# A change to a kernel

A Trainium2 kernel in raw Bass. Each change is traced through the code before it is run; then its result is given, and at the end why.

## The inputs

From the reference program:

~~~python
D_MODEL = 1024
BATCH = 1
SEQ = 1024
DEPTH = 1
DA_HEADS = 4
DA_HEAD_DIM = 64
DA_V_DIM = 2 * DA_HEAD_DIM
GLA_HEADS = 4
GLA_DK = 64
GLA_DV = 128
GLA_GATE_RANK = 16
GLA_TAU = 16.0
GLA_CHUNK = 64
MEM_LEN = 256
XA_HEADS = 4
XA_HEAD_DIM = 128
N_BRANCH = 3
PEER_HEADS = 8
PEER_N_KEYS = 128
PEER_N_EXPERTS = PEER_N_KEYS * PEER_N_KEYS
PEER_QDIM = 256
PEER_TOPK = 16
PEER_TOKEN_BLOCK = 128
Q_BLOCK = 128
RMS_EPS = 1e-6
D_IN_PROJ = (3 * DA_HEADS * 2 * DA_HEAD_DIM + 2 * GLA_HEADS * GLA_DK + 2 * GLA_HEADS * GLA_DV + GLA_GATE_RANK + XA_HEADS * XA_HEAD_DIM + N_BRANCH * D_MODEL)
kernel_name = "hybrid_diffattn_gla_memxattn_peer"
_drawn_inputs = setup_inputs
def setup_inputs(seed: int = 0) -> dict:
    key = jax.random.key(seed)
    ks = iter(jax.random.split(key, 32))
    L, D = DEPTH, D_MODEL
    f32 = jnp.float32
    def nrm(shape, scale):
        return jax.random.normal(next(ks), shape, f32) * scale
    def gain(shape):
        return 1.0 + 0.02 * jax.random.normal(next(ks), shape, f32)
    da_w = DA_HEADS * DA_V_DIM
    gla_w = GLA_HEADS * GLA_DV
    xa_w = XA_HEADS * XA_HEAD_DIM
    return {
        'x': nrm((BATCH, SEQ, D), 1.0),
        'mem': nrm((BATCH, MEM_LEN, D), 1.0),
        'mix_norm_w': gain((L, D)),
        'w_in': nrm((L, D, D_IN_PROJ), D ** -0.5),
        'da_q_norm_w': gain((L, DA_HEAD_DIM)),
        'da_k_norm_w': gain((L, DA_HEAD_DIM)),
        'da_lambda': nrm((L, 4, DA_HEAD_DIM), 0.1),
        'da_out_norm_w': gain((L, DA_V_DIM)),
        'gla_w_gate': nrm((L, GLA_GATE_RANK, GLA_HEADS * GLA_DK), GLA_GATE_RANK ** -0.5),
        'gla_b_gate': nrm((L, GLA_HEADS * GLA_DK), 0.01),
        'gla_out_norm_w': gain((L, GLA_DV)),
        'mem_norm_w': gain((L, D)),
        'w_mem_kv': nrm((L, D, 2 * xa_w), D ** -0.5),
        'xa_q_norm_w': gain((L, XA_HEAD_DIM)),
        'xa_k_norm_w': gain((L, XA_HEAD_DIM)),
        'w_br_da': nrm((L, da_w, D), da_w ** -0.5),
        'w_br_gla': nrm((L, gla_w, D), gla_w ** -0.5),
        'w_br_xa': nrm((L, xa_w, D), xa_w ** -0.5),
        'w_out': nrm((L, D, D), D ** -0.5),
        'ffn_norm_w': gain((L, D)),
        'peer_w_q': nrm((L, D, PEER_HEADS * PEER_QDIM), D ** -0.5),
        'peer_sub_keys': nrm((L, 2, PEER_N_KEYS, PEER_QDIM // 2), (PEER_QDIM // 2) ** -0.5),
        'peer_u': nrm((L, PEER_N_EXPERTS, D), D ** -0.5),
        'peer_v': nrm((L, PEER_N_EXPERTS, D), 0.1),
    }
def setup_inputs(seed=0):
    import zlib
    import numpy as np
    out = dict(_drawn_inputs(seed))
    spreads = {}
    factors = {'mix_norm_w': 3.014,
     'da_q_norm_w': 7.815,
     'da_k_norm_w': 6.785,
     'da_out_norm_w': 49.592,
     'gla_b_gate': 21.89,
     'gla_out_norm_w': 20.088,
     'mem_norm_w': 8.0,
     'xa_q_norm_w': 8.0,
     'xa_k_norm_w': 8.0,
     'ffn_norm_w': 58.279}
    for name, (base, spread) in spreads.items():
        noise = np.random.default_rng([zlib.crc32(name.encode()), seed]).standard_normal(out[name].shape)
        drawn = base * np.exp(spread * noise) if base else spread * noise
        out[name] = jnp.asarray(drawn.astype(out[name].dtype))
    for name, factor in factors.items():
        out[name] = (out[name] * factor).astype(out[name].dtype)
    return out
~~~

## The kernel

This version passes the check below. Parts that the changes do not touch are left out, as marked.

~~~python
from contextlib import ExitStack
import numpy as np
import concourse.bass as bass
from concourse import mybir
F32 = mybir.dt.float32
U32 = mybir.dt.uint32
ALU = mybir.AluOpType
ACT = mybir.ActivationFunctionType
AX = mybir.AxisListType.X
P = 128
HP = 64
D = 1024
SEQ = 1024
KC = D // P
NT = 2
T = NT * P
STEPS = SEQ // T
EPS = 1e-6
DA_H, DA_D, DA_V = 4, 64, 128
GL_H, GL_K, GL_V, GL_R, GL_TAU = 4, 64, 128, 16, 16.0
CH = 64
SUB = 16
CLAMP = 60.0 * GL_TAU
XA_H, XA_D = 4, 128
HEADS, NKEY, TOPK = 8, 128, 16
# ... lines 26 to 28 left out
LOWEST = -3.0e38
WHOLE, SHORT = 4, 4
CAND = WHOLE * TOPK + (TOPK - WHOLE) * SHORT
# ... lines 32 to 36 left out
def constant_table():
# ... lines 38 to 42 left out
    c[:, K_IOTA:K_QS] = np.arange(TOPK)[None]
    c[:, K_QS:K_ID2] = [DA_D ** -0.5 / SLOPE[m // 2] for m in range(2 * DA_H)]
    c[:, K_ID2:K_END] = (p % HP) == np.arange(HP)[None]
    return c
def distance_table():
    dist = np.arange(SEQ)[None] - (SEQ - P) - np.arange(P)[:, None]
    return np.where(dist <= 0, dist, MASKED).astype(np.float32)
# ... lines 50 to 55 stand in the diff
    if n == 0:
        return [("XT", 0, 0), ("XT", 0, 1), ("MK", 0), ("MV", 0), ("MKT", 0), ("XT", 1, 0), ("XT", 1, 1)] + front(1)
    out = [("GG", n), ("GL", n), ("XQ", n)]
    out += [("XQT", n), ("XS", n, 0), ("XS", n, 1), ("XPT", n, 0), ("XO", n, 0), ("XPT", n, 1), ("XO", n, 1)]
    last = len(units()) - 1
# ... lines 61 to 64 left out
    out += [("WT", n, last), ("OV", n, last)]
    out += [("GQK", n), ("GV", n), ("KD", n)] + [("AT", n, t) for t in range(NT)]
    for c in range(T // CH):
        out += [("GO", n, c), ("SU", n, c)]
    out += [("GR", n), ("OT", n, 0), ("OT", n, 1)]
    for hf in range(2):
# ... lines 71 to 76 stand in the diff
    out += [("WQ", n, 3), ("SC", n, 2), ("SC", n, 3)]
    ranks = [[("R", n, t, i) for i in range(RANKS)] for t in range(NT)]
    if n < STEPS:
        f = front(n + 1)
        return out + f[:2] + ranks[0][:2] + f[2:4] + ranks[0][2:] + f[4:5] + ranks[1][:2] + f[5:] + ranks[1][2:]
    return out + ranks[0] + ranks[1]
NBANK = 3
JOBS = [job for n in range(STEPS + 1) for job in places_of(n) if job[0] != "R"]
PLACE = {job: (i % NBANK, i // NBANK) for i, job in enumerate(JOBS)}
W_BLOCKS = []
W_PARTS = {"rows": 4, "cols": 4, "two": 2}
# ... lines 88 to 92 left out
for _n in range(1, STEPS + 1):
# ... lines 94 to 98 left out
    for _hf in range(2):
        for _b in range(3):
            need("in", C_GATE + _b * D + _hf * HALF, ("GATE", _n, _hf, _b), "cols")
            need(f"br{_b}", _hf * HALF, ("BR", _n, _hf, _b), "two")
    for _nb in range(2):
        need("out", _nb * HALF, ("WO", _n, _nb), "rows")
    for _j in range(4):
        need("wq", _j * HALF, ("WQ", _n, _j), "cols")
# ... lines 107 to 115 left out
def weight_blocks(arrays):
    out = np.empty((len(W_STORED), P, W_WIDTH), np.float32)
    for (kind, at, (how, i)), b in W_STORED.items():
        w = arrays[kind].reshape(-1, P, arrays[kind].shape[1]).transpose(1, 0, 2)[:, :, at:at + HALF]
        parts = W_PARTS[how]
# ... lines 121 to 127 left out
NB = HEADS * TOPK
PAIRS = NB // 2
DIAGS, QS = 3, 4
# ... lines 131 to 133 left out
GATHERS = STEPS * NT * NB
def step_of(g):
    return g // (NT * NB) + 1
def row_buffers(g):
    n, rel = step_of(g), g % (NT * NB)
# ... lines 139 to 142 left out
def ring():
    slot, before, use, had = [], [], [], {}
    order = []
    for g in range(GATHERS):
        may = row_buffers(g)
        if g and step_of(g) == STEPS and step_of(g - 1) < STEPS:
            order = [i for i in may if i not in order] + [i for i in order if i in may]
        else:
            order = [i for i in order if i in may] + [i for i in may if i not in order]
        i = order.pop(0)
        order.append(i)
        before.append(had[i][0] if i in had else None)
# ... lines 155 to 161 left out
    return g[-1] // 2 + 1 if g else 0
SPAN = {"GQK": 14, "QT": 1, "GG": 2, "GL": 2, "XQ": 14, "XQT": 3, "XS": 3, "XPT": 3, "XO": 3, "S": 3.3, "WT": 1, "OV": 3, "GV": 16, "KD": 3,
        "AT": 5, "GO": 2, "SU": 2, "GR": 14, "OT": 3, "GATE": 15, "BR": 8, "WO": 14, "X2T": 4, "WQ": 15, "SC": 5, "XT": 2,
        "K": 14, "V": 14, "Q": 14, "KT": 1, "R": 6}
BEFORE, SINCE = {}, {}
# ... lines 167 to 173 stand in the diff
        total = sum(SPAN[p[0]] for p in places[at:end])
        count = NT * PAIRS if m + 1 < STEPS else LAST_RANK
        so_far = 0
        for p in places[at:end]:
            SINCE[p] = NT * PAIRS * m + count * so_far / total
            so_far += SPAN[p[0]]
            BEFORE[p] = NT * PAIRS * m + count * so_far / total
spread()
class Picks:
    def __init__(self, slot):
        self.slot, self.done = slot, 0
    def upto(self, job, share=1.0):
        target = int(SINCE[job] + (BEFORE[job] - SINCE[job]) * share + 0.001)
        while self.done < target:
            self.slot(self.done)
            self.done += 1
    def rest(self):
        while self.done < NT * PAIRS * STEPS:
            self.slot(self.done)
            self.done += 1
def build(nc, a):
    with ExitStack() as ctx:
# ... lines 196 to 203 left out
        iota = consts[:, K_IOTA:K_QS]
# ... lines 205 to 225 left out
        oT_xa = sb("oT_xa", [P, 4, T])
        xr = sb("xr", [P, NT, 2, D])
        idx = sb("idx", [P, NT, NB], U32)
        gw = sb("gw", [P, NT, NB])
# ... lines 230 to 241 left out
        def parts(x, *shape):
            names = "abcd"[:len(shape)]
            if len(shape) == 1:
                return x
            return x.rearrange(f"p ({' '.join(names)}) -> p {' '.join(names)}", **{c: s for c, s in zip(names[1:], shape[1:])})
# ... lines 247 to 271 left out
        oda = parts(xs[:, 0, :], NT, DA_H, DA_V)
        ogl = parts(xs[:, 1, :], NT, GL_H, GL_V)
# ... lines 274 to 282 left out
        oT = [area(4096, 4, T), area(5120, 4, T), oT_xa]
# ... lines 284 to 286 left out
        sc = area(0, NT, 4, NKEY)
        xn2 = area(3072, NT, D)
        xn2T = area(1024, KC, T)
        qp = area(3072, 2, 4 * T)
        hot = area(0, HEADS // 2, TOPK, TOPK)
        cand = area(3072, HEADS, CAND)
        bv = area(3072 + HEADS * CAND, HEADS, TOPK)
# ... lines 294 to 299 stand in the diff
        acc = ctx.enter_context(nc.psum_tensor("acc", [P, D], F32))
        bank_full = [sem(f"bank_full{i}") for i in range(NBANK)]
        bank_free = [sem(f"bank_free{i}") for i in range(NBANK)]
        consts_in = sem("consts_in")
# ... lines 304 to 336 left out
        sm_arg = sem("sm_arg")
        sm_exp = sem("sm_exp")
        route_done = sem("route_done")
        landed = [sem(f"landed{i}") for i in range(ROWS + EXTRA)]
        x2_out = [sem(f"x2_out{t}") for t in range(NT)]
# ... lines 342 to 388 left out
        def _(sp):
            for t in range(NT):
                sp.dma_start(xs[:, t, :], mem_tiles[t]).then_inc(x_in[t], 16)
            for dst, src in CONST_LOADS:
                sp.dma_start(dst, src).then_inc(consts_in, 16)
            loaded = [0]
            def load_blocks(last_job):
                end = max(i for i, block in enumerate(W_BLOCKS) if block[2] == last_job) + 1
                for i in range(loaded[0], end):
                    kind, col, job, (how, part) = W_BLOCKS[i]
                    if i >= W_SLOTS:
                        _, _, was, (was_how, was_part) = W_BLOCKS[i - W_SLOTS]
                        if was_part + 1 == W_PARTS[was_how]:
                            sp.wait_ge(*filled(was))
                        else:
                            sp.wait_ge(w_part_used, W_EARLY.index((was, was_part)) + 1)
                    dst = W[:, i % W_SLOTS, :]
                    sp.dma_start(dst, a["w_blocks"][W_STORED[kind, col, (how, part)]]).then_inc(w_in[i % W_SLOTS], 16)
                loaded[0] = end
            def load_x(n):
                for t in range(NT):
                    sp.dma_start(xs[:, t, :], x_tiles[NT * (n - 1) + t]).then_inc(x_in[t], 16)
            def load_xr(n, t):
                if n > 1:
                    sp.wait_ge(dot_done, NT * NB * (n - 2) + NB * (t + 1))
                sp.wait_ge(x2_out[t], 16 * n)
                for j in range(2):
                    for h in range(2):
                        sp.dma_start(xr[HP * h:HP * (h + 1), t, j, :], x2_halves[NT * (n - 1) + t, j]).then_inc(xr_in[t], 16)
            load_blocks(("MV", 0))
            sp.wait_ge(*filled(("XT", 0, 1)))
            load_x(1)
            load_blocks(("Q", 1))
            sp.wait_ge(*evacuated(("MKT", 0)))
            sp.wait_ge(*evacuated(("MV", 0)))
            sp.dma_start(a["memory"], memory(0)[0]).then_inc(memory_out, 16)
            load_blocks(("XQ", 1))
            sp.dma_start(dist, a["dist"]).then_inc(dist_in, 16)
            for n in range(1, STEPS + 1):
                load_blocks(("GATE", n, 0, 0))
                sp.wait_ge(*filled(("OT", n, 1)))
                load_x(n)
                load_blocks(("WO", n, 0))
                sp.wait_ge(merged_ready, n)
                sp.dma_start(w_ffn, a["ffn_w"].partition_broadcast(P)).then_inc(w_ffn_in, 16)
                load_blocks(("WO", n, 1))
                sp.wait_ge(*evacuated(("WO", n, 1)))
                for t in range(NT):
                    sp.dma_start(y_tiles[NT * (n - 1) + t], xs[:, t, :]).then_inc(x1_out, 16)
                load_blocks(("WQ", n, 0))
                for t in range(NT):
                    sp.wait_ge(xn2_ready, NT * (n - 1) + t + 1)
                    sp.dma_start(x2_tiles[NT * (n - 1) + t], xn2[:, t, :]).then_inc(x2_out[t], 16)
                if n < STEPS:
                    sp.wait_ge(x1_out, 16 * NT * n)
                    load_x(n + 1)
                load_xr(n, 0)
                load_blocks(("WQ", n, 3))
                if n < STEPS:
                    sp.wait_ge(*filled(("XT", n + 1, 1)))
                    sp.wait_ge(memory_out, 16)
                    sp.dma_start(memory(n + 1)[0], a["memory"]).then_inc(memory_in, 16)
                    load_blocks(("Q", n + 1))
# ... lines 452 to 458 stand in the diff
        def _(pool):
            def gather(g):
                if SLOT_BEFORE[g] is not None:
                    pool.wait_ge(rows_added, SLOT_BEFORE[g] // 2 + 1)
                at = g % (NT * NB)
                pool.indirect_dma_start(rows[SLOT[g]], None, a["peer_uv"],
                                        bass.IndirectOffsetOnAxis(ap=idx[:, at // NB, at % NB:at % NB + 1], axis=0)).then_inc(landed[SLOT[g]], 16)
# ... lines 466 to 473 left out
                pool.wait_ge(y_ready, g + 1)
                pool.dma_start(y_tiles[g], fin[:, :]).then_inc(y_out, 16)
            pool.wait_ge(memory_out, 16)
            for n in range(1, STEPS + 1):
# ... lines 478 to 486 stand in the diff
                        if k == ROWS and n + t == 1:
                            x1_back(n, t)
                        gather(first + k)
            store(STEPS, 1)
        @block.tensor
        def _(pe):
# ... lines 493 to 516 left out
            def turn(job, blocks, after):
                picks.upto(job)
                ps, full = claim(pe, job)
                for w in after:
# ... lines 521 to 524 left out
            def turn_x(n):
                for t in range(NT):
                    turn(("XT", n, t), [xs[:, t, k * P:(k + 1) * P] for k in range(KC)], [(xhat_ready, NT * n + t + 1)])
            def project_front(n):
                pe.wait_ge(*evacuated(("XT", n, 1)))
# ... lines 530 to 576 left out
            def diff_attention(n):
                us = units()
                def scores(u):
                    t, h = us[u]
                    cols = (NT * (n - 1) + t + 1) * P
                    for m in range(2):
                        picks.upto(("S", n, u, m))
                        ps, full = claim(pe, ("S", n, u, m))
                        if u == 0 and m == 0:
                            pe.wait_ge(*evacuated(("QT", n, 1)))
                            pe.wait_ge(*evacuated(("KT", n, 1)))
                        rows = slice(DA_D * m, DA_D * (m + 1))
                        for c in range(0, cols, HALF):
                            w = min(HALF, cols - c)
                            mm = pe.matmul(ps[:, c:c + w], qT[rows, h, t * P:(t + 1) * P], kv[rows, c // P:(c + w) // P, 0, h * P:(h + 1) * P], start=True, stop=True)
                        mm.then_inc(full, 1)
# ... lines 593 to 608 left out
            def gla(n):
# ... lines 610 to 625 left out
                for c in range(T // CH):
                    t, c2 = c // 2, c % 2
                    tok = slice(CH * c2, CH * (c2 + 1))
# ... lines 629 to 645 left out
                    for h in range(GL_H):
                        rows = slice(GL_K * (h % 2), GL_K * (h % 2 + 1))
                        mm = pe.matmul(ps[rows, (h // 2) * GL_V:(h // 2 + 1) * GL_V], kdT[tok, t, h // 2, GL_K * (h % 2):GL_K * (h % 2 + 1)],
                                       gv[tok, t, h * GL_V:(h + 1) * GL_V], start=True, stop=True)
# ... lines 650 to 674 left out
            def route(n):
                for t in range(NT):
                    turn(("X2T", n, t), [xn2[:, t, k * P:(k + 1) * P] for k in range(KC)], [(xn2_ready, NT * (n - 1) + t + 1)])
                def score(j):
                    picks.upto(("SC", n, j))
                    ps, full = claim(pe, ("SC", n, j))
                    pe.wait_ge(*evacuated(("WQ", n, j)))
                    for t in range(NT):
                        for i in range(4):
                            mm = pe.matmul(ps[:, (4 * t + i) * NKEY:(4 * t + i + 1) * NKEY], qp[:, j % 2, i * T + t * P:i * T + (t + 1) * P],
                                           keysT[:, i % 2, :], start=True, stop=True)
                    mm.then_inc(full, 1)
# ... lines 687 to 697 stand in the diff
                pe.wait_ge(diag_ready, c + 1)
                for h in range(2):
                    for j in range(2):
                        v = rows[SLOT[2 * c + j]]
                        mm = pe.matmul(acc[HP * j:HP * (j + 1), h * HALF:(h + 1) * HALF], diag[:, c % DIAGS, j, :], v[:, D + h * HALF:D + (h + 1) * HALF],
                                       start=c % PAIRS == 0, stop=c % PAIRS == PAIRS - 1)
                mm.then_inc(rows_added, 1)
            def slot(c):
                if c % (NT * PAIRS):
                    add(c - 1)
            def catch_up(n):
                add(NT * PAIRS * n - 1)
            picks = Picks(slot)
            pe.wait_ge(consts_in, N_CONST)
            for n in range(STEPS + 1):
                if n == 0:
                    turn_x(0)
                    pe.wait_ge(*evacuated(("XT", n, 1)))
# ... lines 716 to 718 left out
                    turn_x(1)
                    project_front(1)
                    continue
# ... lines 722 to 729 left out
            picks.upto(("R", n, 0, RANKS - 1))
# ... lines 731 to 734 left out
        def _(act):
            own = [0]
            def after(ins):
                own[0] += 1
                ins.then_inc(act_own, 1)
                act.wait_ge(act_own, own[0])
            def copy(job, dst, *shape):
                picks.upto(job)
                act.wait_ge(*filled(job))
                act.activation(dst, view(job, *shape), ACT.Copy).then_inc(free_sem(job), 1)
            def norm_rows(ready, squares):
                for t in range(NT):
                    act.wait_ge(*ready[t])
                    after(act.activation(squares, xs[:, t, :], ACT.Square, accum_out=st2[:, t:t + 1]))
                act.activation(st2[:, 2:4], st2[:, 0:2], ACT.Sqrt, scale=1.0 / D, bias=eps[:, 0:1]).then_inc(norm_sq, 1)
            def norm_heads(no, job, src, ready, groups, width, squares=sq):
# ... lines 751 to 756 left out
                act.activation(hs[:, 1, 0:groups], hs[:, 0, 0:groups], ACT.Sqrt, scale=1.0 / width, bias=eps[:, 0:1]).then_inc(hn_rt, 1)
            def square_x(n):
                if n:
                    act.wait_ge(*filled(("MV", 0) if n == 1 else ("GATE", n - 1, 1, 2)))
                norm_rows([(x_in[t], 16 * max(2 * n, 1)) for t in range(NT)], xnT[:, 0:4, :].rearrange("p a b -> p (a b)"))
            def scale_x(n):
                act.wait_ge(norm_rs, n + 1)
                for t in range(NT):
                    act.activation(xs[:, t, :], xs[:, t, :], ACT.Copy, scale=st2[:, 4 + t:5 + t]).then_inc(xhat_ready, 1)
            def project_front(n):
                norm_heads(norm_no("K", n), ("K", n), view(("K", n), 1024), filled(("K", n)), 16, DA_D, sq_front)
                g = NT * (n - 1)
# ... lines 769 to 781 stand in the diff
                if n > 1:
                    picks.upto(("R", n - 1, 1, RANKS - 1))
            def project(n):
                picks.upto(("GG", n))
                act.wait_ge(*filled(("GG", n)))
# ... lines 787 to 789 left out
                for hp in range(2):
                    ins = act.activation(gb[:, hp, :], view(("GL", n), 2, T)[:, hp, :], ACT.Identity, bias=b_gate[:, hp:hp + 1])
                ins.then_inc(free_sem(("GL", n)), 1)
                act.wait_ge(*evacuated(("GL", n)))
                ln = soft.rearrange("p a b -> p (a b)")
                after(act.activation(ln, gb.rearrange("p a b -> p (a b)"), ACT.Abs))
                after(act.activation(ln, ln, ACT.Exp, scale=-1.0))
                act.activation(ln, ln, ACT.Ln, bias=1.0).then_inc(gla_ln, 1)
                norm_heads(norm_no("XQ", n), ("XQ", n), view(("XQ", n), 1024), filled(("XQ", n)), 8, XA_D)
            def gla_prepare(n):
# ... lines 800 to 802 left out
                act.activation(a1, gb.rearrange("p a b -> p (a b)"), ACT.Exp, scale=1.0 / GL_TAU)
                a2 = gqt.rearrange("p a b -> p (a b)")
                act.activation(a2, a2, ACT.Exp, scale=1.0 / GL_TAU)
                a3 = gkt.rearrange("p a b c -> p (a b c)")
                act.activation(a3, a3, ACT.Exp, scale=1.0 / GL_TAU)
                a4 = gkd.rearrange("p a b -> p (a b)")
                act.activation(a4, a4, ACT.Exp, scale=1.0 / GL_TAU)
                picks.upto(("GQK", n), 0.8)
                last = gb.rearrange("p a (c s) -> p (a c) s", s=CH)[:, :, CH - 1]
                act.activation(gebl[:, :], last, ACT.Exp, scale=1.0 / GL_TAU).then_inc(gla_exps, 1)
                copy(("GQK", n), gqk.rearrange("p a b -> p (a b)"), 1024)
            def memory_attention(n):
                copy(("XQT", n), xqT.rearrange("p a b -> p (a b)"), 1024)
                for t in range(NT):
# ... lines 817 to 822 left out
                    for h in range(XA_H):
                        ins = act.activation(px[:, h, :], view(job, XA_H, T)[:, h, :], ACT.Exp, scale=XA_D ** -0.5,
                                             bias=small[:, 4 + h:5 + h], accum_out=small[:, 8 + h:9 + h])
                    ins.then_inc(free_sem(job), 1)
                    copy(("XPT", n, t), pxT.rearrange("p a b c -> p (a b c)"), 1024)
                    copy(("XO", n, t), oT[2][:, :, t * P:(t + 1) * P], 4, P)
            def diff_attention(n):
# ... lines 830 to 845 left out
                def evacuate(u):
                    t, h = us[u]
                    cols = (NT * (n - 1) + t + 1) * P
                    copy(("WT", n, u), wT[:, 0:cols], cols)
# ... lines 850 to 854 left out
            def gla(n):
                norm_heads(norm_no("DA", n), ("GV", n), oda[:, :, :, :].rearrange("p a b c -> p (a b c)"), evacuated(("OV", n, 7)), 8, DA_V)
                copy(("GV", n), gv.rearrange("p a b -> p (a b)"), 1024)
                copy(("KD", n), kdT.rearrange("p a b c -> p (a b c)"), 512)
                for c in range(T // CH):
                    t, c2 = c // 2, c % 2
                    tok = slice(CH * c2, CH * (c2 + 1))
# ... lines 862 to 864 left out
                    act.activation(ogl[tok, t, :, :].rearrange("p a b -> p (a b)"), view(job, 512)[tok, :], ACT.Copy).then_inc(free_sem(job), 1)
            def merge(n):
# ... lines 867 to 871 left out
                copy(("OT", n, 0), oT[0].rearrange("p a b -> p (a b)"), 1024)
                copy(("OT", n, 1), oT[1].rearrange("p a b -> p (a b)"), 1024)
# ... lines 874 to 880 left out
            def route(n):
                picks.upto(("WO", n, 1))
                norm_rows([evacuated(("WO", n, 1))] * NT, xn2[:, 0, :])
                for t in range(NT):
                    copy(("X2T", n, t), xn2T[:, :, t * P:(t + 1) * P], KC, P)
                def scores(j):
# ... lines 887 to 892 stand in the diff
                    if j < 2:
                        act.wait_ge(x2_out[j], 16 * n)
                    copy(("WQ", n, j), qp[:, j % 2, :], 1024)
                    if j:
                        scores(j - 1)
# ... lines 898 to 906 stand in the diff
                act.activation(acts[:, c % QS, :], dots[:, c % QS, :], ACT.Gelu).then_inc(gelu_done, 1)
            def slot(c):
                if (c + 1) % (NT * PAIRS):
                    gelu(c + 1)
            picks = Picks(slot)
            act.wait_ge(const_ready, 1)
            act.activation(lam[:, 2:4], lam[:, 0:2], ACT.Exp).then_inc(lam_exp, 1)
            for n in range(STEPS + 1):
                if n == 0:
                    square_x(0)
                    scale_x(0)
                    norm_heads(1, ("MK", 0), view(("MK", 0), 1024), filled(("MK", 0)), 8, XA_D)
                    copy(("MV", 0), memory(0)[2].rearrange("p a b -> p (a b)"), 1024)
                    copy(("MKT", 0), memory(0)[1].rearrange("p a b -> p (a b)"), 1024)
                    square_x(1)
                    scale_x(1)
                    project_front(1)
                    continue
# ... lines 925 to 934 left out
            picks.upto(("R", STEPS, 0, RANKS - 1))
            gelu(NT * PAIRS * (STEPS - 1))
# ... lines 937 to 939 left out
        def _(dve):
            own = [0]
            def after(ins):
                own[0] += 1
                ins.then_inc(dve_own, 1)
                dve.wait_ge(dve_own, own[0])
            def flat(x):
                names = "abcd"[:len(x.shape) - 1]
                return x.rearrange(f"p {' '.join(names)} -> p ({' '.join(names)})")
            def wide(x, *shape):
                return x.broadcast_to([x.shape[0], *shape])
            def norm_rows(no):
                dve.wait_ge(norm_sq, no)
                ins = dve.reciprocal(st2[:, 4:6], st2[:, 2:4])
                return ins
            def norm_heads(no, src, dst, groups, width, weight, release=None, squares=sq):
# ... lines 956 to 958 left out
                dve.tensor_reduce(hs[:, 0, 0:groups], squares.rearrange("p (g d) -> p g d", d=width), AX, ALU.add).then_inc(hn_ss, 1)
                dve.wait_ge(hn_rt, no)
                after(dve.reciprocal(hs[:, 2, 0:groups], hs[:, 1, 0:groups]))
                ins = dve.tensor_tensor(dst, src, wide(hs[:, 2, 0:groups].unsqueeze(2), groups, width), ALU.mult)
                if release is not None:
                    ins.then_inc(free_sem(release), 1)
# ... lines 965 to 967 left out
                dve.tensor_tensor(weight[0](dst), weight[0](dst), weight[1], ALU.mult).then_inc(hn_done, 1)
# ... lines 969 to 974 left out
            def take_x(n):
                for t in range(NT):
# ... lines 977 to 979 left out
                    dve.tensor_tensor(xnT[:, :, t * P:(t + 1) * P], view(job, KC, P), wide(w_cols[:, min(n, 1), :].unsqueeze(2), KC, P),
                                      ALU.mult).then_inc(free_sem(job), 1)
# ... lines 982 to 989 left out
            def project(n):
# ... lines 991 to 993 left out
                for hp in range(2):
                    ins = dve.tensor_tensor_scan(gb[:, hp, :], reset, soft[:, hp, :], 0.0, ALU.mult, ALU.add)
# ... lines 996 to 998 left out
            def gla_prepare(n):
# ... lines 1000 to 1014 left out
                dve.tensor_scalar(flat(gkt), flat(gkt), CLAMP, None, ALU.min).then_inc(gla_args, 1)
# ... lines 1016 to 1026 left out
                dve.tensor_tensor(flat(gkd), flat(gkd), flat(gqk[:, 2:4, :]), ALU.mult).then_inc(gla_ops, 1)
            def memory_attention(n):
                for t in range(NT):
# ... lines 1030 to 1033 left out
                    dve.tensor_scalar(small[:, 4:8], small[:, 0:4], -XA_D ** -0.5, None, ALU.mult).then_inc(xmax_ready, 1)
# ... lines 1035 to 1038 left out
                    dve.tensor_tensor(px, px, wide(small[:, 8:12].unsqueeze(2), XA_H, T), ALU.mult).then_inc(px_ready, 1)
            def diff_attention(n):
                us = units()
                dve.wait_ge(dist_in, 16 * n)
                def maxima(u):
# ... lines 1044 to 1046 left out
                    for m in range(2):
# ... lines 1048 to 1054 left out
                        dve.tensor_scalar(small[:, 14 + i:15 + i], small[:, 22 + i:23 + i], -SLOPE[h], None, ALU.mult).then_inc(smax_ready, 1)
                def combine(u):
# ... lines 1057 to 1064 left out
                    dve.scalar_tensor_tensor(w, w, small[:, z:z + 1], p1[:, 0:cols], ALU.mult, ALU.add).then_inc(wgt_ready, 1)
# ... lines 1066 to 1077 left out
            def gla(n):
# ... lines 1079 to 1083 left out
                for t in range(NT):
# ... lines 1085 to 1088 left out
                    for c2 in range(2):
                        tok = slice(CH * c2, CH * (c2 + 1))
                        ins = dve.tensor_tensor(at_s[tok, t, c2, :, :].rearrange("p (hp two) s -> p two hp s", two=2), ps[tok, :, :, :],
                                                tri[tok, :].unsqueeze(1).unsqueeze(1).broadcast_to([CH, 2, 2, CH]), ALU.mult)
                    ins.then_inc(free_sem(job), 1)
                for c in range(T // CH):
# ... lines 1095 to 1097 left out
                    for h in range(GL_H):
                        i = 4 * (h // 2) + c
                        rows = slice(GL_K * (h % 2), GL_K * (h % 2 + 1))
                        ins = dve.scalar_tensor_tensor(state[rows, h, :], state[rows, h, :], gebl[rows, i:i + 1], view(job, 2, GL_V)[rows, h // 2, :],
                                                       ALU.mult, ALU.add)
                    ins.then_inc(free_sem(job), 1)
                    dve.wait_ge(*evacuated(job))
            def merge(n):
# ... lines 1106 to 1109 left out
                dve.tensor_tensor(g2, view(job, 1024), g2, ALU.mult).then_inc(free_sem(job), 1)
                dve.wait_ge(*evacuated(job))
                g3 = gr.rearrange("p t (h d) -> p (t h) d", d=GL_V)
                dve.tensor_tensor(g3, g3, wide(w_glo[:, :].unsqueeze(1), 8, GL_V), ALU.mult).then_inc(gr_ready, 1)
# ... lines 1114 to 1116 left out
                for hf in range(2):
                    m = flat(merged[:, 4 * hf:4 * hf + 4, :])
                    for b in range(3):
# ... lines 1120 to 1124 left out
                        dve.tensor_tensor(m if b == 0 else flat(tmp), view(job, 1024), flat(sg), ALU.mult).then_inc(free_sem(job), 1)
                        dve.wait_ge(*evacuated(job))
                        if b:
                            ins = dve.tensor_tensor(m, m, flat(tmp), ALU.add)
                            if (hf, b) == (1, 2):
                                ins.then_inc(merged_ready, 1)
                            else:
                                after(ins)
                for t in range(NT):
                    dve.wait_ge(x_in[t], 16 * (2 * n + 1))
                for nb in range(2):
# ... lines 1136 to 1139 left out
                    dve.tensor_tensor(x, view(job, NT, HALF), x, ALU.add).then_inc(free_sem(job), 1)
            def top16(values, best, where, between=()):
                for step in range(2):
                    s = slice(8 * step, 8 * step + 8)
                    for v, b in zip(values, best):
                        ins = dve.max(b[:, s], v)
                    after(ins)
                    for v, b, w in zip(values, best, where):
                        ins = dve.max_index(w[:, s], b[:, s], v)
                    after(ins)
                    if between:
                        picks.upto(*between[step])
                    if step == 0:
                        for v, b in zip(values, best):
                            ins = dve.match_replace(v, b[:, s], v, LOWEST)
                        after(ins)
            def route(n):
                picks.upto(("WO", n, 1))
                after(norm_rows(2 * n + 1))
                dve.wait_ge(w_ffn_in, 16 * n)
                for t in range(NT):
                    dve.scalar_tensor_tensor(xn2[:, t, :], xs[:, t, :], st2[:, 4 + t:5 + t], w_ffn, ALU.mult, ALU.mult).then_inc(xn2_ready, 1)
                order = [("WQ", n, 2), ("WQ", n, 3), ("SC", n, 3), ("K", n + 1)]
                for j in range(4):
                    if n < STEPS and j == 1:
                        norm_rows(2 * n + 2).then_inc(norm_rs, 1)
                    if n < STEPS and j == 2:
                        take_x(n + 1)
                    picks.upto(("SC", n, j))
# ... lines 1169 to 1242 stand in the diff
                    g = 2 * c + j
                    u = rows[SLOT[g]][:, 0:D]
                    dve.wait_ge(landed[SLOT[g]], 16 * SLOT_USE[g])
                    dve.tensor_tensor_reduce(out=u, in0=u, in1=xr[:, t, j, :], scale=1.0, scalar=0.0, op0=ALU.mult, op1=ALU.add,
                                             accum_out=dots[:, c % QS, j:j + 1]).then_inc(dot_done, 1)
            def weigh(c):
# ... lines 1249 to 1251 left out
                at = 2 * (c % PAIRS)
                for j in range(2):
                    ins = dve.tensor_scalar(diag[:, c % DIAGS, j, :], ident2, acts[:, c % QS, j:j + 1],
                                            gw[:, c // PAIRS % NT, at + j:at + j + 1], ALU.mult, ALU.mult)
                ins.then_inc(diag_ready, 1)
            def begin(n):
                dve.wait_ge(xr_in[0], 64 * n)
                dot(NT * PAIRS * (n - 1))
            def slot(c):
                n, rel = c // (NT * PAIRS) + 1, c % (NT * PAIRS)
                if rel == PAIRS + 1:
                    finish(n, 0)
                weigh(c)
                if rel + 1 == PAIRS:
                    dve.wait_ge(xr_in[1], 64 * n)
                if rel + 1 < NT * PAIRS:
                    dot(c + 1)
            def finish(n, t):
                g = NT * (n - 1) + t
                dve.wait_ge(fin_in, 16 * (g + 1))
                dve.wait_ge(rows_added, (g + 1) * PAIRS)
                dve.tensor_tensor(fin[:, :], acc[:, :], fin[:, :], ALU.add).then_inc(y_ready, 1)
# ... lines 1274 to 1277 left out
            dve.tensor_tensor(w_qs[:, :, :], wide(w_q64[:, :].unsqueeze(1), 2 * DA_H, DA_D), wide(qscale.unsqueeze(2), 2 * DA_H, DA_D), ALU.mult)
            dve.tensor_scalar(w_dao[:, :], w_dao[:, :], 1.0 - LAM_INIT, None, ALU.mult)
            for i in range(2):
                x, z = lam_in[:, 2 * i * DA_D:(2 * i + 1) * DA_D], lam_in[:, (2 * i + 1) * DA_D:(2 * i + 2) * DA_D]
                ins = dve.tensor_tensor_reduce(out=x, in0=x, in1=z, scale=1.0, scalar=0.0, op0=ALU.mult, op1=ALU.add, accum_out=lam[:, i:i + 1])
            ins.then_inc(const_ready, 1)
# ... lines 1284 to 1338 left out
~~~

## The check

Each version is built for the chip and then run in the instruction-level simulator with its race detector on. The run must end, and the outputs must be finite and agree with the reference within bounds. A version can fail by a data race, a semaphore race, a deadlock, NaN or inf, wrong values, a read of memory that it has not written, or a refusal by the build. The simulator fills memory that was never written with NaN and refuses most reads of bytes that still belong to an earlier tile. The race detector takes semaphore waits and drains, with what follows from them, as order. Queue order serves between TensorE's matmuls and transposes, except in the row-tile case below; on another engine it does not order a compute instruction's write after an earlier compute instruction's read, whatever the distance. It also counts as data races, when nothing orders them, two engines on one PSUM bank and 32-partition quadrant, reads included; two matmuls from different row tiles of one tiling mode into one bank and quadrant; and two Pool instructions in which different Q7 cores both read or both write the same 16 partitions, the cores being counted from each operand's start partition. A wait on an engine's compute instruction covers its earlier compute instructions. Most reads of SBUF or PSUM bytes last written under another tensor's name are refused, padding included.

## Change 1, to the kernel above

~~~diff
--- before.py
+++ after.py
@@ -50,6 +50,12 @@
 def units():
     return [(t, h) for t in range(NT) for h in range(DA_H)]
 RANKS = 6
+ROUNDS = HEADS // 2
+FIRST_PICK = ("R", 1, 0, 2 * 2)
+def routed(n, t, j=ROUNDS - 1):
+    if n == 1:
+        return ROUNDS + 1 if t else j + 1
+    return ROUNDS + 1 + NT * (n - 2) + t + 1
 def front(n):
     return [("K", n), ("V", n), ("KT", n, 0), ("KT", n, 1), ("Q", n), ("QT", n, 0), ("QT", n, 1)]
 def places_of(n):
@@ -71,6 +77,13 @@
         for b in range(3):
             out += [("GATE", n, hf, b), ("BR", n, hf, b)]
     out += [("WO", n, 0), ("WO", n, 1)] + [("X2T", n, t) for t in range(NT)]
+    if n == 1:
+        ranks = [[("R", n, 0, 2 * j), ("R", n, 0, 2 * j + 1)] for j in range(ROUNDS)]
+        last = [("R", n, 1, i) for i in range(RANKS)]
+        out += [("WQ", n, 0), ("SC", n, 0)] + ranks[0] + [("WQ", n, 1), ("SC", n, 1)] + ranks[1]
+        out += [("WQ", n, 2), ("XT", n + 1, 0), ("XT", n + 1, 1), ("SC", n, 2)] + ranks[2] + [("WQ", n, 3), ("SC", n, 3)] + ranks[3]
+        f = front(n + 1)
+        return out + f[:5] + last[:2] + f[5:] + last[2:]
     out += [("WQ", n, 0), ("WQ", n, 1), ("SC", n, 0), ("WQ", n, 2), ("SC", n, 1)]
     if n < STEPS:
         out += [("XT", n + 1, 0), ("XT", n + 1, 1)]
@@ -167,7 +180,7 @@
 LAST_RANK = 8
 def spread():
     places = [p for n in range(STEPS + 1) for p in places_of(n)]
-    starts = [places.index(("R", m, 1, 0)) for m in range(1, STEPS + 1)]
+    starts = [places.index(FIRST_PICK if m == 1 else ("R", m, 1, 0)) for m in range(1, STEPS + 1)]
     for p in places[:starts[0]]:
         BEFORE[p] = SINCE[p] = 0
     for m, (at, end) in enumerate(zip(starts, starts[1:] + [len(places)])):
@@ -294,6 +307,12 @@
         bj = area(4096, 4, HEADS, TOPK).bitcast(U32)
         tif = area(4608, 16, TOPK)
         bf = sb("bf", [P, 8, HEADS, TOPK])
+        first = oT_xa.rearrange("p a b -> p (a b)")
+        hot_1 = parts(first[:, 0:512], 2, TOPK, TOPK)
+        cand_1 = parts(first[:, 512:512 + 2 * CAND], 2, CAND)
+        bv_1 = parts(first[:, 736:768], 2, TOPK)
+        bj_1 = parts(first[:, 768:896], 4, 2, TOPK).bitcast(U32)
+        tif_1 = parts(first[:, 896:960], 4, TOPK)
         tv = area(5120, NT, 16, TOPK)
         ti = area(5632, NT, 16, TOPK).bitcast(U32)
         bank = [ctx.enter_context(nc.psum_tensor(f"bank{i}", [P, 1024], F32)) for i in range(NBANK)]
@@ -452,7 +471,7 @@
                 load_xr(n, 1)
                 if n < STEPS:
                     load_blocks(("XQ", n + 1))
-                    sp.wait_ge(route_done, NT * n)
+                    sp.wait_ge(route_done, routed(n, 1))
                     sp.dma_start(dist, a["dist"]).then_inc(dist_in, 16)
             sp.wait_ge(y_out, 16 * SEQ // P)
         @block.gpsimd
@@ -478,9 +497,12 @@
                 if n == STEPS:
                     pool.wait_ge(*filled(("WQ", n, 3)))
                 for t in range(NT):
-                    pool.wait_ge(route_done, NT * (n - 1) + t + 1)
+                    if n + t > 1:
+                        pool.wait_ge(route_done, routed(n, t))
                     first = NT * NB * (n - 1) + NB * t
                     for k in range(NB):
+                        if n + t == 1 and k % (NB // ROUNDS) == 0:
+                            pool.wait_ge(route_done, routed(n, t, k * ROUNDS // NB))
                         if k == ROWS and n + t > 1:
                             store(*((n, 0) if t else (n - 1, 1)))
                             x1_back(n, t)
@@ -687,11 +709,17 @@
                 pe.wait_ge(*evacuated(("X2T", n, 1)))
                 for j in range(4):
                     channel_major(("WQ", n, j), xn2T)
+                    if n == 1:
+                        if j == 2:
+                            turn_x(n + 1)
+                        score(j)
+                        continue
                     if j:
                         score(j - 1)
                     if j == 2 and n < STEPS:
                         turn_x(n + 1)
-                score(3)
+                if n > 1:
+                    score(3)
             def add(c):
                 if c % PAIRS == 0 and c:
                     pe.wait_ge(y_ready, c // PAIRS)
@@ -769,13 +797,14 @@
                 if kv_released(n):
                     act.wait_ge(rows_added, kv_released(n))
                 copy(("V", n), kv[:, g:g + NT, 1, :], NT, 512)
-                if n > 1:
+                if n > 2:
                     ranked(n - 1, 0)
                 for t in range(NT):
                     copy(("KT", n, t), kv[:, g + t, 0, :].rearrange("p (h s) -> p h s", h=DA_H), DA_H, P)
                 norm_heads(norm_no("Q", n), ("Q", n), view(("Q", n), 1024), filled(("Q", n)), 16, DA_D, sq_front)
+                if n > 2:
+                    gelu(NT * PAIRS * (n - 2))
                 if n > 1:
-                    gelu(NT * PAIRS * (n - 2))
                     ranked(n - 1, 1)
                 for t in range(NT):
                     copy(("QT", n, t), qT[:, :, t * P:(t + 1) * P], DA_H, P)
@@ -887,6 +916,22 @@
                     if j:
                         act.wait_ge(top_done, 4 * (n - 1) + j)
                     copy(("SC", n, j), sc.rearrange("p a b c -> p (a b c)"), 1024)
+                if n == 1:
+                    for j in range(4):
+                        if j < 2:
+                            act.wait_ge(x2_out[j], 16 * n)
+                        copy(("WQ", n, j), qp[:, j % 2, :], 1024)
+                        if j:
+                            ranked_round(j - 1)
+                        if j == 1:
+                            square_x(n + 1)
+                        scores(j)
+                        if j == 1:
+                            scale_x(n + 1)
+                            picks.upto(FIRST_PICK)
+                            gelu(0)
+                    ranked_round(3)
+                    return
                 for j in range(4):
                     if j == 2 and n < STEPS:
                         square_x(n + 1)
@@ -898,9 +943,14 @@
                     if j == 2 and n < STEPS:
                         scale_x(n + 1)
                 scores(3)
+            def ranked_round(j):
+                picks.upto(("R", 1, 0, 2 * j))
+                act.wait_ge(sm_arg, routed(1, 0, j))
+                x = bf[:, 4, 2 * j:2 * j + 2, :].rearrange("p a b -> p (a b)")
+                act.activation(x, x, ACT.Exp).then_inc(sm_exp, 1)
             def ranked(n, t):
                 picks.upto(("R", n, t, 1))
-                act.wait_ge(sm_arg, NT * (n - 1) + t + 1)
+                act.wait_ge(sm_arg, routed(n, t))
                 act.activation(bf[:, 4, :, :].rearrange("p a b -> p (a b)"), bf[:, 4, :, :].rearrange("p a b -> p (a b)"), ACT.Exp).then_inc(sm_exp, 1)
             def gelu(c):
                 act.wait_ge(dot_done, 2 * c + 2)
@@ -1169,74 +1219,88 @@
                     dve.wait_ge(*evacuated(("SC", n, j)))
                     rows = [(t, i) for t in range(NT) for i in range(4)]
                     top16([sc[:, t, i, :] for t, i in rows], [tv[:, t, 4 * j + i, :] for t, i in rows], [ti[:, t, 4 * j + i, :] for t, i in rows],
-                          [(order[j], 0.4), (order[j], 0.8)] if j < 2 else [])
+                          [(order[j], 0.4), (order[j], 0.8)] if j < 2 and n > 1 else [])
                     dve.memset(st2[:, 7:8], 0.0).then_inc(top_done, 1)
+                    if n == 1:
+                        if j == 2:
+                            begin(n)
+                        rank(n, 0, j)
                 if n < STEPS:
                     keys(n + 1)
-                rank(n, 0)
+                if n > 1:
+                    rank(n, 0)
                 if n < STEPS:
                     queries(n + 1)
                 picks.upto(("R", n, 0, RANKS - 1))
                 if n > 1:
                     finish(n - 1, 1)
-                begin(n)
+                if n > 1:
+                    begin(n)
                 rank(n, 1)
-            def rank(n, t):
+            tables, tables_1 = (hot, cand, bv, bj, tif), (hot_1, cand_1, bv_1, bj_1, tif_1)
+            def rank(n, t, j=None):
                 def part(i):
-                    picks.upto(("R", n, t, i))
+                    picks.upto(("R", n, t, i if j is None else 2 * j + i // 3))
+                heads = slice(0, HEADS) if j is None else slice(2 * j, 2 * j + 2)
+                nh = heads.stop - heads.start
+                groups = slice(2 * heads.start, 2 * heads.stop)
+                hot, cand, bv, bj, tif = tables if j is None else tables_1
+                b = bf[:, :, heads, :]
                 part(0)
-                v = tv[:, t, :, :].rearrange("p (h two) k -> p h two k", two=2)
+                v = tv[:, t, groups, :].rearrange("p (h two) k -> p h two k", two=2)
                 dve.tensor_tensor(cand[:, :, 0:WHOLE * TOPK].rearrange("p h (a b) -> p h a b", b=TOPK),
-                                  wide(v[:, :, 0, 0:WHOLE].unsqueeze(3), HEADS, WHOLE, TOPK), wide(v[:, :, 1, :].unsqueeze(2), HEADS, WHOLE, TOPK), ALU.add)
+                                  wide(v[:, :, 0, 0:WHOLE].unsqueeze(3), nh, WHOLE, TOPK), wide(v[:, :, 1, :].unsqueeze(2), nh, WHOLE, TOPK), ALU.add)
                 after(dve.tensor_tensor(cand[:, :, WHOLE * TOPK:].rearrange("p h (a b) -> p h a b", b=SHORT),
-                                        wide(v[:, :, 0, WHOLE:].unsqueeze(3), HEADS, TOPK - WHOLE, SHORT),
-                                        wide(v[:, :, 1, 0:SHORT].unsqueeze(2), HEADS, TOPK - WHOLE, SHORT), ALU.add))
+                                        wide(v[:, :, 0, WHOLE:].unsqueeze(3), nh, TOPK - WHOLE, SHORT),
+                                        wide(v[:, :, 1, 0:SHORT].unsqueeze(2), nh, TOPK - WHOLE, SHORT), ALU.add))
                 pos = flat(bj[:, 0, :, :])
-                top16([cand[:, h, :] for h in range(HEADS)], [bv[:, h, :] for h in range(HEADS)], [bj[:, 0, h, :] for h in range(HEADS)])
-                dve.tensor_tensor(bf[:, 4, :, :], bv, wide(bv[:, :, 0:1], HEADS, TOPK), ALU.subtract).then_inc(sm_arg, 1)
+                top16([cand[:, h, :] for h in range(nh)], [bv[:, h, :] for h in range(nh)], [bj[:, 0, h, :] for h in range(nh)])
+                dve.tensor_tensor(b[:, 4, :, :], bv, wide(bv[:, :, 0:1], nh, TOPK), ALU.subtract).then_inc(sm_arg, 1)
                 part(1)
-                dve.tensor_copy(flat(bf[:, 5, :, :]), pos)
+                dve.tensor_copy(flat(b[:, 5, :, :]), pos)
                 dve.tensor_scalar(flat(bj[:, 1, :, :]), pos, 4, None, ALU.logical_shift_right)
                 dve.tensor_scalar(flat(bj[:, 2, :, :]), pos, 2, None, ALU.logical_shift_right)
                 dve.tensor_scalar(flat(bj[:, 3, :, :]), pos, SHORT - 1, None, ALU.bitwise_and)
-                after(dve.tensor_copy(flat(tif), flat(ti[:, t, :, :])))
-                dve.tensor_copy(flat(bf[:, 0, :, :]), flat(bj[:, 1, :, :]))
-                dve.tensor_copy(flat(bf[:, 1, :, :]), flat(bj[:, 2, :, :]))
-                after(dve.tensor_copy(flat(bf[:, 2, :, :]), flat(bj[:, 3, :, :])))
+                after(dve.tensor_copy(flat(tif), flat(ti[:, t, groups, :])))
+                dve.tensor_copy(flat(b[:, 0, :, :]), flat(bj[:, 1, :, :]))
+                dve.tensor_copy(flat(b[:, 1, :, :]), flat(bj[:, 2, :, :]))
+                after(dve.tensor_copy(flat(b[:, 2, :, :]), flat(bj[:, 3, :, :])))
                 after(dve.tensor_scalar(pos, pos, TOPK - SHORT, None, ALU.bitwise_and))
-                dve.tensor_copy(flat(bf[:, 3, :, :]), pos)
-                after(dve.scalar_tensor_tensor(flat(bf[:, 0, :, :]), flat(bf[:, 1, :, :]), float(WHOLE - WHOLE * TOPK // SHORT), flat(bf[:, 0, :, :]),
+                dve.tensor_copy(flat(b[:, 3, :, :]), pos)
+                after(dve.scalar_tensor_tensor(flat(b[:, 0, :, :]), flat(b[:, 1, :, :]), float(WHOLE - WHOLE * TOPK // SHORT), flat(b[:, 0, :, :]),
                                                ALU.add, ALU.max))
-                after(dve.scalar_tensor_tensor(flat(bf[:, 1, :, :]), flat(bf[:, 5, :, :]), float(WHOLE * TOPK), flat(bf[:, 3, :, :]), ALU.is_lt, ALU.mult))
-                after(dve.tensor_tensor(flat(bf[:, 1, :, :]), flat(bf[:, 1, :, :]), flat(bf[:, 2, :, :]), ALU.add))
+                after(dve.scalar_tensor_tensor(flat(b[:, 1, :, :]), flat(b[:, 5, :, :]), float(WHOLE * TOPK), flat(b[:, 3, :, :]), ALU.is_lt, ALU.mult))
+                after(dve.tensor_tensor(flat(b[:, 1, :, :]), flat(b[:, 1, :, :]), flat(b[:, 2, :, :]), ALU.add))
+                halves = 2 if j is None else 1
                 key = tif.rearrange("p (h two) k -> p h two k", two=2)
                 for s in range(2):
-                    for half in range(2):
+                    for half in range(halves):
                         if s or half:
                             part(1 + 2 * s + half)
-                        hh = slice(half * HEADS // 2, (half + 1) * HEADS // 2)
-                        after(dve.tensor_tensor(hot, wide(bf[:, s, hh, :].unsqueeze(3), HEADS // 2, TOPK, TOPK),
-                                                wide(iota.unsqueeze(1).unsqueeze(1), HEADS // 2, TOPK, TOPK), ALU.is_equal))
-                        after(dve.tensor_tensor(hot, hot, wide(key[:, hh, s, :].unsqueeze(2), HEADS // 2, TOPK, TOPK), ALU.mult))
-                        ins = dve.tensor_reduce(flat(bf[:, 2 + s, hh, :]), hot.rearrange("p h a b -> p (h a) b"), AX, ALU.add)
+                        hh = slice(half * nh // halves, (half + 1) * nh // halves)
+                        after(dve.tensor_tensor(hot, wide(b[:, s, hh, :].unsqueeze(3), nh // halves, TOPK, TOPK),
+                                                wide(iota.unsqueeze(1).unsqueeze(1), nh // halves, TOPK, TOPK), ALU.is_equal))
+                        after(dve.tensor_tensor(hot, hot, wide(key[:, hh, s, :].unsqueeze(2), nh // halves, TOPK, TOPK), ALU.mult))
+                        ins = dve.tensor_reduce(flat(b[:, 2 + s, hh, :]), hot.rearrange("p h a b -> p (h a) b"), AX, ALU.add)
                         after(ins)
                 part(5)
-                for j in range(2):
+                here = slice(TOPK * heads.start, TOPK * heads.stop)
+                for half in range(2):
                     for h in range(2):
-                        i1, i2 = (flat(bf[HP * j:HP * (j + 1), w, :, :]).rearrange("p (i a) -> p a i", a=2)[:, h, :] for w in (2, 3))
-                        dve.scalar_tensor_tensor(idx[HP * h:HP * (h + 1), t, :].rearrange("p (i j) -> p j i", j=2)[:, j, :], i1, float(NKEY), i2,
+                        i1, i2 = (flat(b[HP * half:HP * (half + 1), w, :, :]).rearrange("p (i a) -> p a i", a=2)[:, h, :] for w in (2, 3))
+                        dve.scalar_tensor_tensor(idx[HP * h:HP * (h + 1), t, here].rearrange("p (i j) -> p j i", j=2)[:, half, :], i1, float(NKEY), i2,
                                                  ALU.mult, ALU.add)
-                dve.wait_ge(sm_exp, NT * (n - 1) + t + 1)
-                after(dve.tensor_reduce(bf[:, 6, :, 0], bf[:, 4, :, :], AX, ALU.add))
-                after(dve.reciprocal(bf[:, 6, :, 1], bf[:, 6, :, 0]))
-                for j in range(2):
+                dve.wait_ge(sm_exp, routed(n, t, ROUNDS - 1 if j is None else j))
+                after(dve.tensor_reduce(b[:, 6, :, 0], b[:, 4, :, :], AX, ALU.add))
+                after(dve.reciprocal(b[:, 6, :, 1], b[:, 6, :, 0]))
+                for half in range(2):
                     for h in range(2):
-                        tok = slice(HP * j, HP * (j + 1))
-                        ins = dve.tensor_tensor(gw[HP * h:HP * (h + 1), t, :].rearrange("p (e i j) -> p j e i", j=2, i=TOPK // 2)[:, j, :, :],
-                                                bf[tok, 4, :, :].rearrange("p e (i a) -> p a e i", a=2)[:, h, :, :],
-                                                wide(bf[tok, 6, :, 1].unsqueeze(2), HEADS, TOPK // 2), ALU.mult)
+                        tok = slice(HP * half, HP * (half + 1))
+                        ins = dve.tensor_tensor(gw[HP * h:HP * (h + 1), t, here].rearrange("p (e i j) -> p j e i", j=2, i=TOPK // 2)[:, half, :, :],
+                                                b[tok, 4, :, :].rearrange("p e (i a) -> p a e i", a=2)[:, h, :, :],
+                                                wide(b[tok, 6, :, 1].unsqueeze(2), nh, TOPK // 2), ALU.mult)
                 ins.then_inc(route_done, 1)
-                dve.wait_ge(route_done, NT * (n - 1) + t + 1)
+                dve.wait_ge(route_done, routed(n, t, ROUNDS - 1 if j is None else j))
             def dot(c):
                 t = c // PAIRS % NT
                 for j in range(2):
~~~

### Trace

1. Hunks in order.
 - Head: adds `ROUNDS` = 4, `FIRST_PICK` = ("R",1,0,4) and `routed`, the value table for `route_done`, `sm_arg`, `sm_exp`.
 - `places_of`: step 1 gets its own job order, which changes the PSUM bank turns.
 - `spread`: the first step's row work starts at `FIRST_PICK`.
 - Buffers: `hot_1`, `cand_1`, `bv_1`, `bj_1`, `tif_1` laid over `oT_xa`.
 - Sync queue: the `dist` load waits `routed(n, 1)`.
 - Pool: step 1, tile 0 waits per round of 32 gathers.
 - PE `route`: step 1 issues `score(j)` right after WQ j.
 - ACT `project_front`: `ranked(n-1, 0)` and the opening `gelu` run only for n > 2.
 - ACT `route`: a step 1 branch with `ranked_round` and `gelu(0)`.
 - ACT: `ranked_round` added, `ranked` waits `routed(n, t)`.
 - DVE `route` and `rank`: a round per j in step 1, `begin(1)` inside the loop, `rank` taking two heads.

2. Counts in `routed`. n = 1, t = 0 gives j+1 = 1, 2, 3, 4; n = 1, t = 1 gives 5; n = 2 gives 5+0+0+1 = 6 and 7; n = 4 gives 10 and 11. `rank` runs five times in step 1 and twice in each later step, with one increment each of `sm_arg` and `route_done`. ACT gives `sm_exp` four times through `ranked_round`, once through `ranked(1, 1)`, and twice per later step. The values agree.

3. Sizes over `oT_xa`, [128, 4, 256] = 1024 floats. `CAND` = 64 + 12·4 = 112, so `cand_1` is 512 to 736, `bv_1` 32 floats to 768, `bj_1` 4·2·16 = 128 to 896, `tif_1` 4·16 = 64 to 960. In a round, `halves` = 1 and `nh` = 2, so `hot` needs 2·16·16 = 512. All fits, under one tensor name.

4. Does anyone else still use `oT_xa` then? Its reader in step 1 is the branch-2 product on PE, issued before WO; DVE's first write there follows `evacuated(("SC", 1, 0))`, later on PE. Its next writer is ACT's `copy(("XO", 2, t), ...)`, whose P·V product is fed by DVE's `px_ready`, issued after the rounds on the same queue, and a wait covers earlier instructions. No conflict found.

5. Pool waits. k % 32 == 0 gives k = 0, 32, 64, 96 and j = k·4/128 = 0, 1, 2, 3, so waits of 1 to 4. Round j writes `here` = slice(32j, 32j+32) of `idx` and `gw`, exactly the columns then gathered. Closed.

6. Bank order in step 1. Places list WQ0, SC0, WQ1, SC1, WQ2, XT0, XT1, SC2, WQ3, SC3. PE issues WQ j, at j = 2 `turn_x(2)`, then `score(j)`: the same order. Closed.

7. ACT order in step 1, by hand:
 - j = 0: wait `x2_out[0]`, copy WQ0, `scores(0)`, which ends in `copy(("SC", n, j), ...)`.
 - j = 1: copy WQ1, `ranked_round(0)`, `square_x(2)`, `scores(1)`, `scale_x(2)`, then `picks.upto(FIRST_PICK)` and `gelu(0)`.
 - j = 2: copy WQ2, `ranked_round(1)`, `scores(2)`.
 So `gelu(0)` stands on the ACT queue ahead of the copies of WQ2 and of SC2.

8. What does `gelu(0)` need? `act.wait_ge(dot_done, 2 * c + 2)` with c = 0 asks for `dot_done` ≥ 2. The printed increments of `dot_done` are in `dot(c)`, two per call. `dot(0)` is called from `begin`, at `dot(NT * PAIRS * (n - 1))` with n = 1; the other call is `dot(c + 1)` in the DVE `slot`, which never gives pair 0.

9. When does DVE reach `begin(1)`? In its loop over j:
 - j = 0: wait `evacuated(("SC", 1, 0))`, `top16`, `rank(1, 0, 0)`.
 - j = 1: the same, then `rank(1, 0, 1)`.
 - j = 2: `picks.upto(("SC", n, 2))`, then `dve.wait_ge(*evacuated(("SC", n, j)))`, `top16`, and only then `if j == 2: begin(n)`.
 `begin` therefore comes after the evacuation of SC2.

10. Could SC2 be evacuated without ACT passing `gelu(0)`? The free increment of SC2 is the one on ACT's `copy(("SC", 1, 2), ...)`. PE cannot even fill SC2 first, for `score(2)` waits `evacuated(("WQ", 1, 2))`, and WQ2's copy too is behind `gelu(0)`. The Trainium skill's PSUM page gives ScalarE a strict FIFO queue, and a semaphore wait on that queue blocks what follows. The ring is: ACT waits on `dot_done`, DVE gives it after SC2, SC2 needs WQ2's and its own copy, both later on ACT.

11. Could an early DVE slot run a dot in time? `SINCE` and `BEFORE` are 0 for places before `FIRST_PICK`, and ("SC", 1, 2) lies before it, as do R 0 to 3. No `slot` runs on DVE before `begin(1)`. The ring stays closed.

12. A second look at `picks.upto(FIRST_PICK)` ahead of `gelu(0)`. `upto` goes to `BEFORE`, which includes the place's own span of 6: 128·6/total. The total from there to ("R", 2, 1, 0) comes to roughly 670, so the target is probably 1, and ACT's `slot(0)` issues `gelu(1)`, which waits `dot_done` ≥ 4. That lifts the unmet value: pair 1 is dotted in DVE's `slot(0)` after `weigh(0)`, again after `begin`. Part of the unit order is left out, so the exact 1 is not certain, but the ring of step 10 does not depend on it.

13. Remaining places, briefly. `ranked_round(0)` before `scores(1)` is itself met: DVE raises `sm_arg` to 1 in `rank(1, 0, 0)` needing only SC0. DVE then waits `sm_exp` ≥ 1, which ACT gives there. `rank(1, 0, 1)` waits `sm_exp` ≥ 2, from `ranked_round(1)`, which is also behind `gelu(0)`; so DVE stops already inside round 1, before even reaching SC2. In `project_front(2)`, dropping `ranked(1, 0)` and `gelu(0)` matches their move into `route(1)`.

14. Weighing. Counts, scratch layout, gathers and bank order hold. The ring between ACT's `dot_done` wait and DVE's `begin(1)` involves no timing and is met in step 1 on every schedule, before any output of that step's routing. No earlier race was found on the printed lines. The forecast is a deadlock: ACT held at the first Gelu wait, DVE at `sm_exp` ≥ 2, PE at the evacuation of WQ2, Pool at round 1 or later.

Verdict before the run: it deadlocks (chance of passing: 3 in 100).

### Result

The version deadlocked.

~~~text
DeadlockException: Deadlock detected!
simulate(): machine quiescent with 16 timeline(s) still parked — deadlock:
  Core 0: ACT waits for DVE, DVE waits for ACT.
  Core 0: ACT is stuck at I-12651 (Activation, kernel.py:9
~~~

## Trying a fix

Steps 7 to 10 found this: "ACT waits for DVE, DVE waits for ACT" is `gelu(0)` wanting `dot_done` 2 against DVE's `begin(1)`; the line for I-12651 is cut. Step 13's `sm_exp` 2 is DVE's first stop. `picks.upto(FIRST_PICK)` and `ranked_round(2)` behind WQ3 form two further rings.

~~~diff
--- before.py
+++ after.py
@@ -922,5 +922,5 @@
                             act.wait_ge(x2_out[j], 16 * n)
                         copy(("WQ", n, j), qp[:, j % 2, :], 1024)
-                        if j:
+                        if 0 < j < 3:
                             ranked_round(j - 1)
                         if j == 1:
@@ -929,6 +929,7 @@
                         if j == 1:
                             scale_x(n + 1)
-                            picks.upto(FIRST_PICK)
+                        if j == 2:
                             gelu(0)
+                            ranked_round(2)
                     ranked_round(3)
                     return
~~~

`gelu(0)` now follows SC2's copy, which lets DVE reach `begin(1)`. The slots by place come to about 1, 2, 5 and 6 at R 4, R 5, WQ3 and SC3. With `ranked_round(2)` ahead of WQ3's copy, DVE gets `sm_exp` 3 and issues the dots that ACT's Gelus before WQ3 want. The risk is the earlier gathers: row buffers and waits in left-out lines may race with step 1's routing. That leaves moderate confidence. Chance of passing: 66 in 100.

The patched version passed the check.

The run confirms that the patch ends the deadlock under the checker, though the patched version was not run on a chip. The patch cures the fault. WQ3's copy now waits behind `ranked_round(2)`, so that overlap is given up. The try's "`gelu(0)` wanting `dot_done` 2" is false of the wait met first: `picks.upto(FIRST_PICK)` has target 1, so `gelu(1)` asks for 4. No run tested the `ranked_round(2)` move alone. The further ring that the try finds in `picks.upto(FIRST_PICK)` rests in part on the wait of DVE's `weigh`, which stands in left-out lines, and was not run alone either.

## Why change 1 failed

The rule comes from the code: a wait blocks its queue, so the increment it asks for must not depend on work queued behind it, the work inside `picks.upto` included. In the kernel before the change `gelu(0)` stood in `project_front(2)`, after all four score copies of step 1. A chip would hang too: the PSUM page calls ScalarE's queue strict FIFO.

The trace in hindsight. The forecast was right. Steps 7 to 11 decided it, and step 13 found the wait where DVE really stops; step 10's longer ring through SC2 is also closed but lies beyond that stop.

Step 14 is false in "Pool at round 1 or later": Pool stops in round 0, where its first gather into a reused row buffer waits for `rows_added`, which PE has not raised; nor could it pass `routed(1, 0, 1)` = 2, since DVE stops before the second `route_done`. Its "before any output of that step's routing" is too strong as well: `rank(1, 0, 0)` finishes, so round 0's `idx` and `gw` are written and `route_done` reaches 1 before the stop.

Step 4 rests partly on left-out lines, such as the branch-2 product's. The patched version's pass supports the counts, scratch layout and bank order under the checker.

To carry over. When a change moves a wait on another engine's result earlier in an in-order queue, list what that engine must pass before it gives the result, and check that none of it needs work queued behind the moved wait, work hidden inside a helper such as `picks.upto` included.
